# A change to a kernel

A Trainium2 kernel in raw Bass. Each change is traced through the code before it is run; then its result is given, and at the end why.

## The inputs

From the reference program:

~~~python
D_MODEL = 2048
BATCH = 1
SEQ = 256
DEPTH = 1
CTX_LEN = 256
GRID_W = 64
EPS = 1e-6
N_MOD = 6
CONV_DIM = 2048
CONV_WIDTH = 31
DN_HEADS = 16
DN_DK = 128
DN_DV = 128
DN_QK = DN_HEADS * DN_DK
DN_V = DN_HEADS * DN_DV
SHORT_CONV = 5
CHUNK = 64
PEER_HEADS = 8
PEER_KEYS = 128
PEER_EXPERTS = PEER_KEYS * PEER_KEYS
PEER_QDIM = 256
PEER_HALF = PEER_QDIM // 2
PEER_TOPK = 16
PEER_BLOCK = 128
COL_GLU = 2 * CONV_DIM
COL_QKV = 2 * DN_QK + DN_V
COL_Z = DN_V
COL_AB = 4 * DN_HEADS
COL_BR = 2 * D_MODEL
IN_COLS = COL_GLU + COL_QKV + COL_Z + COL_AB + COL_BR
BRANCH_WIDTH = 1024
N_BRANCH = 3
A_HEADS = 8
A_KEY = 128
A_VAL = BRANCH_WIDTH // A_HEADS
A_FDIM = A_HEADS * A_KEY
A_CHUNK = 64
B_HEADS = 8
B_HDIM = BRANCH_WIDTH // B_HEADS
B_CONV = 4
B_C = 8.0
C_HDIM = 64
C_HEADS = BRANCH_WIDTH // C_HDIM
C_GROUPS = 2
C_STATE = 128
C_CONV = 4
C_CHUNK = 128
C_CONV_DIM = BRANCH_WIDTH + 2 * C_GROUPS * C_STATE
IN_COLS_2 = sum(SPLITS)
_first_inputs = second_inputs
def setup_inputs(seed=0):
    out = dict(first_inputs(seed))
    for name, value in second_inputs(seed + 1).items():
        if name != "x":
            out[name + "_2"] = value
    return out
def setup_inputs(seed=0):
    import zlib
    import numpy as np
    out = dict(_drawn_inputs(seed))
    spreads = {}
    factors = {'conv_b': 3.73,
     'conv_ln_g': 2.973,
     'conv_ln_b': 5.666,
     'dn_norm_g': 3.004,
     'ssd_d_2': 28.961}
    for name, (base, spread) in spreads.items():
        noise = np.random.default_rng([zlib.crc32(name.encode()), seed]).standard_normal(out[name].shape)
        drawn = base * np.exp(spread * noise) if base else spread * noise
        out[name] = jnp.asarray(drawn.astype(out[name].dtype))
    for name, factor in factors.items():
        out[name] = (out[name] * factor).astype(out[name].dtype)
    return out
~~~

## The kernel

This version passes the check below. Parts that the changes do not touch are left out, as marked.

~~~python
import concourse.bass as bass
from concourse import mybir
from contextlib import ExitStack
P = 128
D = 2048
KT = D // P
L = 256
EPS = 1e-6
SLOTS = 4
HEADS = 16
SHORT = 5
WIDTH = 31
# ... lines 13 to 31 left out
def flat(ap):
    return ap.rearrange("p s c -> p (s c)")
# ... lines 34 to 37 left out
        sem = lambda name: ctx.enter_context(nc.semaphore(name))
        at = -(-nc.sbuf_base // 32) * 32
        self.arena = sb("arena", [P, 200, L])
        self.rounded = [nc.alloc_sbuf_tensor_at(f"rounded{q}", [P, 4, L], F32R, offset=at + q * 4 * L * 4)
                        for q in range(50)]
# ... lines 43 to 45 left out
        self.ident, self.ones = self.cst[:, 0:P], self.cst[:, P:2 * P]
# ... lines 47 to 49 left out
        self.eps, self.neg_a = sb("eps", [P, 2]), sb("neg_a", [P, 1])
        self.gst = sb("gst", [P, 4, 2])[:]
        self.norm_cols = sb("norm_cols", [P, 48])
        self.ps = [ctx.enter_context(nc.psum_tensor(f"bank{b}", [P, 512], F32)) for b in range(8)]
# ... lines 54 to 59 left out
        self.tile_done, self.tile_out = sem("tile_done"), sem("tile_out")
# ... lines 61 to 66 left out
        self.keys_in = sem("peer_keys_in")
# ... lines 68 to 71 left out
    def sem(self, stage, name):
        if stage not in self.stage_sems:
            taken = self.stage_sems[stage] = []
            def finish():
                self.nc.clear_and_free_semaphores(taken)
                self.nc.all_engine_barrier()
            stage.callback(finish)
        self.stage_sems[stage].append(self.nc.alloc_semaphore(name))
        return self.stage_sems[stage][-1]
    def t(self, slot, n):
        return self.arena[:, slot:slot + n, :]
    def r(self, slot, n):
        return self.rounded[slot // 4][:, slot % 4:slot % 4 + n, :]
# ... lines 85 to 92 left out
    def col(self, name):
        a, b = COL_AT[name]
        return self.cols[:, a:b]
# ... lines 96 to 108 left out
    s0, e0 = k.seq, k.evacs
# ... lines 110 to 183 left out
def split(k, name, src, hi, lo, slots=KT, saves=0):
    with ExitStack() as stage:
        high, low = k.sem(stage, f"{name}_high"), k.sem(stage, f"{name}_low")
        block = stage.enter_context(k.nc.Block())
        @block.scalar
        def _(act):
            if saves:
                act.wait_ge(k.saved, 16 * saves)
            for q in range(0, slots, 4):
                act.activation(k.r(hi + q, 4), k.t(src + q, 4), ACT.Copy).then_inc(high, 1)
        @block.vector
        def _(dve):
            for q in range(0, slots, 4):
                dve.wait_ge(high, q // 4 + 1)
                dve.tensor_tensor(k.r(lo + q, 4), k.t(src + q, 4), k.r(hi + q, 4), ALU.subtract).then_inc(low, 1)
# ... lines 199 to 228 left out
        sem = k.raw_loaded[r] if following is None else k.slot_loaded[r]
# ... lines 230 to 233 left out
    s, e0 = k.raws, k.evacs
# ... lines 235 to 301 left out
        sem = lambda n: k.sem(stage, n)
        cols_in, chunk_in = sem("cols_in"), [sem(f"mod_chunk_in{i}") for i in range(8)]
        silu_done, step, kept, turned, out_done = (sem(f"mod_{s}") for s in ("silu", "step", "kept", "turned", "out"))
# ... lines 305 to 379 left out
        sem = lambda s: k.sem(stage, f"{name}_{s}")
        squared, added, root, inverse, scaled, written = (sem(s) for s in (
            "squared", "added", "root", "inverse", "scaled", "written"))
# ... lines 383 to 416 left out
def grid_conv_side(k):
# ... lines 418 to 422 left out
    sums = [flat(k.t(176 + 2 * a, 2)) for a in range(2)]
# ... lines 424 to 444 left out
    def vector(dve):
# ... lines 446 to 452 left out
        def tap(pair, n, q, a):
# ... lines 454 to 459 left out
            else:
# ... lines 461 to 465 left out
                ins = dve.scalar_tensor_tensor(out=o, in0=i, scalar=w, in1=o, op0=ALU.mult, op1=ALU.add)
            ins.then_inc(step, 1)
        def add_row(g, first, p, j):
# ... lines 469 to 474 left out
            else:
# ... lines 476 to 478 left out
                ins = dve.scalar_tensor_tensor(out=(whole if kt == KT - 1 else sums)[a], in0=rows, scalar=s,
# ... lines 480 to 497 left out
def channel_norm(k, name, tile, tiles, per_sum, n, scale, bias, tmp0, before=None, after=None, beside=None):
    nc = k.nc
    tmp = lambda r: k.t(tmp0 + 2 * r, 2).rearrange("p s c -> p (s c)")[:, 0:n]
    sums = 4 // per_sum
    bank = (lambda r: k.ps[r]) if per_sum == 1 else (lambda r: k.ps[0])
    nafter = 2 if after is not None else 1
    with ExitStack() as stage:
        sem = lambda s: k.sem(stage, f"{name}_{s}")
        activated, squared, summed, root, inverse, scaled = (sem(s) for s in (
            "activated", "squared", "summed", "root", "inverse", "scaled"))
# ... lines 508 to 537 left out
        def _(act):
            with act.Fori(0, tiles // 4) as g:
# ... lines 540 to 542 left out
                for r in range(sums):
                    act.wait_ge(summed, g * sums + (r + 1))
                    act.activation(tmp(r), bank(r * per_sum)[:, 0:n], ACT.Sqrt, bias=bias,
                                   scale=scale).then_inc(root, 1)
                if beside is not None:
                    beside(act, g)
def short_conv(k, dve, step, freed, pairs, tmp):
    taps = [SHORT // 2] + [q for q in range(SHORT) if q != SHORT // 2]
    bufs = len(tmp)
    for p, pair in enumerate(pairs):
        for n, q in enumerate(taps):
            for b, (slot, width, w0, j) in enumerate(pair):
# ... lines 555 to 563 left out
                else:
# ... lines 565 to 567 left out
                    ins = dve.scalar_tensor_tensor(out=o[:, :, a:z], in0=x[:, :, a + s:z + s], scalar=w,
# ... lines 569 to 575 left out
def query_stage(k, w, hi, lo, w_next):
    nc = k.nc
    s, e0 = k.raws, k.evacs
# ... lines 579 to 582 left out
    square = lambda t: k.t(197 + t % 2, 1)[:, 0, :]
    tmp = (192, 174)
    with ExitStack() as stage:
        sem = lambda n: k.sem(stage, f"query_{n}")
        summed, meaned, centred, squared, added, step, silued = (sem(n) for n in (
# ... lines 588 to 622 left out
        def _(act):
            def high(j, q):
                if q == 0:
                    act.wait_ge(k.raw_loaded[j % 2], 16 * ((s + j) // 2) + 16)
                act.wait_ge(k.half_done, 2 * (s + j) + q - 1)
                act.activation(k.staged(0, q), k.raw(j % 2)[:, q * 1024:(q + 1) * 1024], ACT.Copy).then_inc(k.hi_done, 1)
# ... lines 629 to 659 left out
        def _(dve):
            def low(j, q):
                dve.wait_ge(k.hi_done, 2 * (s + j) + q + 1)
                dve.tensor_tensor(k.staged(1, q), k.raw(j % 2)[:, q * 1024:(q + 1) * 1024], k.staged(0, q),
                                  ALU.subtract).then_inc(k.lo_done, 1)
# ... lines 665 to 679 left out
def conv_stage(k, w, following3, scratch):
# ... lines 681 to 685 left out
    square = lambda n: k.t(184 + 2 * (n % 4), 2)
# ... lines 687 to 693 left out
    with ExitStack() as stage:
        sem = lambda n: k.sem(stage, f"conv_{n}")
        tile_ready, tile_kept, ln_root, ln_scaled_first, ln_scaled, ln_done, step, kept = (sem(n) for n in (
            "tile_ready", "tile_kept", "ln_root", "ln_inverse", "ln_scaled", "ln_done", "step", "kept"))
        wab_in, tri_in, product, a_step, v_step, turned, cums, sign_set, rows_turned, rows_kept = (sem(n) for n in (
            "wab_in", "tri_in", "product", "gate_act", "gate_dve", "turned", "cums", "sign_set", "rows_turned", "rows_kept"))
        sq_done, summed, root, inverse, norm_turned, norm_kept, norm_out, split_high, split_low = (sem(n) for n in (
# ... lines 701 to 761 left out
        def _(pe):
            def sums(first, last):
                for n in range(first, last):
                    pe.wait_ge(sq_done, n + 1)
                    wide = 4 if n < HEADS else 2
                    at = 4 * n if n < HEADS else 4 * HEADS + 2 * (n - HEADS)
                    sq = flat(square(n))
                    for c in range(wide):
                        mm = pe.matmul(k.ps[7][:, at + c:at + c + 1], sq[:, c * P:(c + 1) * P], k.ones[:, 0:1],
                                       start=True, stop=True)
                    mm.then_inc(summed, 1)
# ... lines 773 to 823 left out
        def _(act):
# ... lines 825 to 827 left out
            def keep(n):
                p, b = n // 2, n % 2
                slot, width, _w0, j = pairs[p][b]
                act.wait_ge(step, 10 * p + 9 + b)
                act.activation(k.t(slot + width * j, width), k.t(tmp[n % 4], width), ACT.Silu).then_inc(kept, 1)
            def squares(first, last):
                for n in range(first, last):
                    if n >= 4:
                        act.wait_ge(summed, n - 3)
                    if n >= 2 * K_FIRST:
                        act.wait_ge(kept, n - 2 * K_FIRST + 1)
                    if n < HEADS:
                        act.activation(square(n), k.t(80 + 2 * n, 2), ACT.Square).then_inc(sq_done, 1)
                    else:
                        act.activation(square(n)[:, 0:1, :], k.t(160 + n - HEADS, 1), ACT.Square).then_inc(sq_done, 1)
            act.activation(k.rstd[:, 0:L], k.ps[5][:, 0:L], ACT.Sqrt, bias=k.eps[:, 0:1], scale=1.0 / D).then_inc(ln_root, 1)
            for t in range(KT):
                act.wait_ge(ln_scaled, t + 1)
                act.activation(x(t), x(t), ACT.Silu, bias=k.col("ln_b")[:, t:t + 1],
                               scale=k.col("ln_g")[:, t:t + 1]).then_inc(ln_done, 1)
# ... lines 848 to 970 left out
def delta_prepare(k, w, hi, lo, slot_of, following3, scratch):
    nc = k.nc
    s, e0 = k.raws, k.evacs
# ... lines 974 to 979 left out
    turned = flat(k.t(184, 4))
# ... lines 981 to 993 left out
    with ExitStack() as stage:
        sem = lambda n: k.sem(stage, f"prep_{n}")
# ... lines 996 to 1003 left out
        def _(sp):
# ... lines 1005 to 1028 left out
            for j in range(tiles):
                for i in (2 * j - 5, 2 * j - 4):
# ... lines 1031 to 1037 left out
                    for h in at_half(i, 6):
                        sp.wait_ge(masked, h + 1)
                        sp.wait_ge(qg_done, h + 1)
                        sp.dma_start(scratch["aq"][h], aq[h % 2]).then_inc(aq_out[h % 2], 16)
# ... lines 1042 to 1052 left out
        def _(pe):
# ... lines 1054 to 1063 left out
            for i in range(halves):
                j, q = i // 2, i % 2
                if q == 0 and j >= 4:
                    pe.wait_ge(k.tile_out, e0 + j - 3)
# ... lines 1068 to 1079 left out
        def _(act):
            def high(j, q):
                if q == 0:
                    act.wait_ge(k.raw_loaded[j % 2], 16 * ((s + j) // 2) + 16)
                act.wait_ge(k.half_done, 2 * (s + j) + q - 1)
                act.activation(k.staged(0, q), k.raw(j % 2)[:, q * 1024:(q + 1) * 1024], ACT.Copy).then_inc(k.hi_done, 1)
            def evacuate(j):
                act.wait_ge(k.half_done, 2 * (s + j + 1))
                if j == 0:
                    act.wait_ge(k.spilled, 96)
                if j == 32:
# ... lines 1091 to 1097 stand in the diff
                    act.wait_ge(k.spilled, 96)
                if h >= 2:
# ... lines 1100 to 1105 left out
            def differences(h, d):
# ... lines 1107 to 1109 left out
                for c in range(CHUNKS):
                    ins = act.activation(e[h % 2][:, d, c, :], grow[h % 2][:, d, c, :], ACT.Relu,
                                         bias=percol(k.gsum, h, c, d), scale=-1.0)
                if d == 1:
                    ins.then_inc(relu_done, 1)
            def decays(h, d):
                act.wait_ge(relu_done, h + 1)
                for c in range(CHUNKS):
                    ins = act.activation(e[h % 2][:, d, c, :], e[h % 2][:, d, c, :], ACT.Exp,
                                         bias=lnbeta(h, c, d), scale=-1.0)
                if d == 1:
                    ins.then_inc(e_done, 1)
            for i in range(halves):
# ... lines 1123 to 1128 stand in the diff
                for h in at_half(i, 2):
                    row_exp(h)
# ... lines 1131 to 1140 left out
        def _(pool):
# ... lines 1142 to 1152 left out
            for n in range(4):
                clear(n)
                if n == 1:
                    for b in range(2):
                        pool.wait_ge(m_out[b], 16 * 8)
                        pool.wait_ge(attn_done, HEADS)
# ... lines 1159 to 1161 left out
        def _(dve):
            def low(j, q):
                dve.wait_ge(k.hi_done, 2 * (s + j) + q + 1)
                dve.tensor_tensor(k.staged(1, q), k.raw(j % 2)[:, q * 1024:(q + 1) * 1024], k.staged(0, q),
                                  ALU.subtract).then_inc(k.lo_done, 1)
            def differences(h):
# ... lines 1168 to 1170 left out
                for d in range(2):
                    ins = dve.tensor_tensor(e[h % 2][:, d], gsum4[:, :, d, h:h + 1].broadcast_to([P, CHUNKS, P]),
# ... lines 1173 to 1221 left out
            for i in range(halves):
                low(i // 2, i % 2)
# ... lines 1224 to 1239 left out
                        left[0] -= 1
            for _ in range(left[0]):
# ... lines 1242 to 1248 stand in the diff
    flat4 = lambda ap: ap.rearrange("p c t -> p (c t)")
    at = lambda slot, n: flat(k.t(slot, n))
    mat = both(at(16, 4))
    invt = [both(at(20 + 4 * b, 4)) for b in range(2)]
# ... lines 1253 to 1258 stand in the diff
    aq = [at(184 + 4 * b, 4) for b in range(2)]
    attn, qg = ([a[:, 512 * m:512 * m + 512].rearrange("p (d c t) -> p d c t", c=2, d=2) for a in aq] for m in range(2))
    pair = at(192, 2).rearrange("p (m d t) -> p m d t", m=2, d=2)
    state, vn = ([pair[:, m, d, :] for d in range(2)] for m in range(2))
# ... lines 1263 to 1271 stand in the diff
    percol = lambda ap, h, c, d: ap[:, 32 * c + 16 * d + h:32 * c + 16 * d + h + 1]
    quarter = lambda b: slice(32 * b, 32 * b + 32)
    LOW, HIGH = slice(0, 64), slice(64, 128)
    with ExitStack() as stage:
        sem = lambda n: k.sem(stage, f"dn_{n}")
        sem2 = lambda n: [sem(f"{n}{d}") for d in range(2)]
        zeroed, mat_in, y_in = (sem(n) for n in ("invt_zeroed", "matrix_in", "y_in"))
# ... lines 1279 to 1286 stand in the diff
        z5_kept, z6_kept, w_kept = (sem2(n) for n in ("z5_kept", "z6_kept", "w_kept"))
        new_ready, vn_done, snew_ready, s_done = (sem2(n) for n in ("new_ready", "vn_done", "snew_ready", "s_done"))
        block = stage.enter_context(nc.Block())
        @block.sync
        def _(sp):
            def matrix_in(n):
# ... lines 1293 to 1295 left out
                sp.dma_start(mat.rearrange("p d c t -> p (d c t)"), matrix_of(scratch["m"], n)).then_inc(mat_in, 16)
            def inverses_in(n):
# ... lines 1298 to 1300 left out
                for m, (dst, done) in enumerate(((turned, turned_in), (plain, plain_in))):
                    first = 4 * m * P + (n // 8) * 2 * P + (n % 8) * 4
                    src = bass.AP(scratch["inv"].tensor, first * 1024, [[32, P], [32 * 1024, 8], [1, 32]])
                    sp.dma_start(dst[n % 2].rearrange("p d c t -> p (d c) t"), src).then_inc(done[n % 2], 16)
            def values_in(n):
                if n >= 2:
                    sp.wait_ge(tr_ready, n - 1)
                sp.dma_start(flat4(vst[n % 2]), scratch["v"][:, 2 * n:2 * n + 2].rearrange("p s c -> p (s c)")).then_inc(v_in[n % 2], 16)
            def attention_in(n):
                if n >= 2:
                    sp.wait_ge(o_ready, n - 1)
                sp.dma_start(aq[n % 2], scratch["aq"][n]).then_inc(aq_in[n % 2], 16)
# ... lines 1313 to 1320 left out
            for n in range(1, HEADS):
# ... lines 1322 to 1328 left out
                if n == 1:
                    sp.dma_start(k.t(y_slot, 16), scratch["y"]).then_inc(y_in, 16)
        @block.gpsimd
        def _(pool):
# ... lines 1333 to 1336 left out
            for n in range(HEADS):
# ... lines 1338 to 1352 left out
                else:
                    for d in range(2):
                        pool.wait_ge(new_ready[d], 4 * (n - 1))
                    pool.wait_ge(w_ready, n - 1)
# ... lines 1357 to 1367 left out
                from_diagonal(r6, turned[n % 2], (1, 1, 0, 0), r6_set)
        @block.tensor
        def _(pe):
            def turn(n):
# ... lines 1372 to 1376 left out
                for c in range(CHUNKS):
                    pe.transpose(ahead(n, T0)[:, c, :], key(n)[:, c, :], k.ident[:])
                for c in range(CHUNKS):
                    mm = pe.transpose(ahead(n, T1)[:, c, :], vst[n % 2][:, c, :], k.ident[:])
                mm.then_inc(tr_ready, 1)
            def level(out, lhs, rhs, ready):
                for c in range(CHUNKS):
                    mm = pe.matmul(out[:, c, :], lhs[:, c, :], rhs[:, c, :], start=True, stop=True)
                mm.then_inc(ready, 1)
# ... lines 1386 to 1393 stand in the diff
                pe.wait_ge(x5_kept, n + 1)
                if n >= 1:
# ... lines 1396 to 1401 stand in the diff
                pe.wait_ge(d6_set, n + 1)
                pe.wait_ge(y5_kept, n + 1)
                pe.wait_ge(ksc_done, 2 * (n + 1))
                pe.wait_ge(kneg_done, 2 * (n + 1))
                level(ahead(n, X6), n6, d6, x6_ready)
# ... lines 1407 to 1418 stand in the diff
                                       stop=True)
                mm.then_inc(w_ready, 1)
            def new(h, s):
# ... lines 1422 to 1428 left out
                if s == 2:
                    pe.wait_ge(aq_in[h % 2], 16 * (h // 2 + 1))
                    if h > 0:
                        pe.wait_ge(o_kept, 2 * h)
                for d in range(2):
# ... lines 1434 to 1436 left out
                    mm = pe.matmul(bank(S[d])[:, 1, :], invt[h % 2][:, d, c, :], vtok[h % 2][:, c, :], start=True,
                                   stop=(s == 0))
                    if s > 0:
                        mm = pe.matmul(bank(S[d])[:, 1, :], wt[:, d, c, :], state[d], start=False, stop=True)
                    mm.then_inc(new_ready[d], 1)
                if s >= 2:
                    for d in range(2):
                        c = ORDER[d][s]
                        mm = pe.matmul(bank(O[c])[:, 0, :], state[d], qg[h % 2][:, d, c, :], start=(s == 2), stop=False)
                        if s == 2:
                            mm.then_inc(o_ready2[d], 1)
            def old(h, s):
                for d in range(2):
                    c = ORDER[d][s]
                    pe.wait_ge(vn_done[d], 4 * h + s + 1)
                    if s < 3:
                        pe.matmul(bank(S[d])[:, 2, :], ksc[h % 2][:, d, c, :], vn[d], start=True,
                                  stop=True).then_inc(snew_ready[d], 1)
                if s >= 2:
                    for d in range(2):
                        c = ORDER[d][s]
# ... lines 1458 to 1463 stand in the diff
            z5_(0)
            x6_(0)
            z6_(0)
            for h in range(HEADS):
                after = h + 1 < HEADS
# ... lines 1469 to 1471 left out
                if after:
                    x5_(h + 1)
                new(h, 1)
                if after:
                    turn(h + 1)
                old(h, 1)
                if after:
                    y5_(h + 1)
                new(h, 2)
                if after:
                    z5_(h + 1)
# ... lines 1483 to 1492 stand in the diff
                for d in range(2):
                    act.wait_ge(new_ready[d], 4 * h + s + 1)
                    act.copy(vn[d], bank(S[d])[:, 1, :]).then_inc(vn_done[d], 1)
            def values(n):
                act.wait_ge(tr_ready, n + 1)
# ... lines 1498 to 1500 left out
                act.copy(vtok[n % 2], ahead(n, T1)).then_inc(vtok_done, 1)
            def x5_out(n):
# ... lines 1503 to 1505 left out
                act.copy(x5, ahead(n, X5)).then_inc(x5_kept, 1)
            def x6_out(n):
# ... lines 1508 to 1510 left out
                act.copy(x6, ahead(n, X6)).then_inc(x6_kept, 1)
            def z5_out(n):
# ... lines 1513 to 1515 left out
                z = ahead(n, Z5)
                for b in (0, 2):
                    act.copy(invt[n % 2][quarter(b), 0, :, quarter(b + 1)], z[quarter(b), :, quarter(b + 1)])
                act.copy(r6[quarter(2), :, quarter(3)], z[quarter(2), :, quarter(3)]).then_inc(z5_kept[0], 1)
# ... lines 1520 to 1529 stand in the diff
            x6_out(0)
            z6_out(0)
# ... lines 1532 to 1551 stand in the diff
                dve.wait_ge(tr_ready, n + 1)
                for d in range(2):
                    dve.tensor_tensor(dst[:, d], ahead(n, T0), col(table, n, d), ALU.mult).then_inc(done, 1)
            def y5_out(n):
                dve.wait_ge(y5_ready, n + 1)
                dve.wait_ge(d6_set, n + 1)
                y = ahead(n, Y5)
                dve.tensor_copy(d6[quarter(1), :, quarter(0)], y[quarter(1), :, quarter(0)])
                dve.tensor_copy(d6[quarter(2), :, quarter(3)], y[quarter(2), :, quarter(3)]).then_inc(y5_kept, 1)
            def z5_out(n):
# ... lines 1562 to 1564 left out
                z = ahead(n, Z5)
# ... lines 1566 to 1568 left out
            def z6_out(n):
                dve.wait_ge(z6_ready, n + 1)
                dve.tensor_copy(invt[n % 2][HIGH, 1, :, LOW], ahead(n, Z6)[HIGH, :, LOW]).then_inc(z6_kept[1], 1)
            def w_kept_(h):
                dve.wait_ge(w_ready, h + 1)
                for d in range(2):
                    src = side(h, W0 + d)
# ... lines 1576 to 1581 left out
            def new_state(h, s):
                for d in range(2):
                    c = ORDER[d][s]
                    dve.wait_ge(snew_ready[d], 3 * h + s + 1)
                    if s == 0:
                        dve.tensor_copy(state[d], bank(S[d])[:, 2, :]).then_inc(s_done[d], 1)
                    else:
                        dve.wait_ge(s_done[d], 3 * h + s)
                        if s == 2:
                            dve.wait_ge(o_ready2[d], h + 1)
                        dve.scalar_tensor_tensor(out=state[d], in0=state[d], scalar=percol(k.etot, h, c, d),
                                                 in1=bank(S[d])[:, 2, :], op0=ALU.mult, op1=ALU.add).then_inc(s_done[d], 1)
# ... lines 1594 to 1600 stand in the diff
            scaled(0, kneg, k.negegc, kneg_done)
            y5_out(0)
            z5_out(0)
            z6_out(0)
            for h in range(HEADS):
# ... lines 1606 to 1629 stand in the diff
        block = stage.enter_context(k.nc.Block())
        @block.vector
# ... lines 1632 to 1634 left out
def output_stage(k, weights, o_hi, o_lo, br_slot, y_slot, x_slot, following3, x_saved):
    nc = k.nc
    s, e0 = k.raws, k.evacs
    tiles = 48
# ... lines 1639 to 1645 stand in the diff
        x_in, gated, merged, m_high, m_low, x_done, squared, spread, summed, root, inverted, row_ready, scaled, t_high, t_low = (
            sem(n) for n in ("x_in", "gated", "merged", "m_high", "m_low", "x_done", "squared", "prescaled", "summed", "root",
                             "inverted", "row_ready", "scaled", "t_high", "t_low"))
        block = stage.enter_context(nc.Block())
        @block.sync
        def _(sp):
            sp.dma_start(k.t(x_slot, 16), k.i["x"]).then_inc(x_in, 16)
            for j in range(2, tiles):
                sp.wait_ge(k.lo_done, 2 * (s + j - 2) + 2)
                sp.dma_start(k.raw(j % 2), w(j)).then_inc(k.raw_loaded[j % 2], 16)
                if j in (36, 38, 40, 42):
                    c = (j - 36) * 2
                    sp.wait_ge(x_done, KT)
# ... lines 1659 to 1665 stand in the diff
        @block.tensor
        def _(pe):
            def sums(m):
                pe.wait_ge(squared, m + 1)
                for tt in range(2):
                    mm = pe.matmul(k.ps[4 + tt][:, 0:1], tile(SQ, m % 4)[:, tt * P:(tt + 1) * P], k.ones[:, 0:1],
                                   start=(m == 0), stop=(m == KT - 1))
                mm.then_inc(summed, 1)
            def spread_row():
                pe.wait_ge(inverted, 1)
                for tt in range(2):
                    mm = pe.matmul(k.ps[6][:, tt * P:(tt + 1) * P], inverse[:, tt:tt + 1].broadcast_to([P, P]), k.ident[:],
                                   start=True, stop=True)
                mm.then_inc(row_ready, 1)
            for i in range(halves):
                j, q = i // 2, i % 2
                if i == 64:
                    sums(14)
                    sums(15)
                    spread_row()
                if q == 0 and j >= 4:
                    pe.wait_ge(k.tile_out, e0 + j - 3)
# ... lines 1688 to 1706 left out
        def _(act):
            def high(j, q):
                if q == 0:
                    act.wait_ge(k.raw_loaded[j % 2], 16 * ((s + j) // 2) + 16)
                act.wait_ge(k.half_done, 2 * (s + j) + q - 1)
                act.activation(k.staged(0, q), k.raw(j % 2)[:, q * 1024:(q + 1) * 1024], ACT.Copy).then_inc(k.hi_done, 1)
            def merged_high(m):
                act.wait_ge(merged, m + 1)
                act.activation(k.r(M_HI + m, 1), k.t(M_LO + m, 1), ACT.Copy).then_inc(m_high, 1)
            def square(m):
# ... lines 1717 to 1725 left out
            for i in range(halves):
# ... lines 1727 to 1733 left out
                if i == 65:
                    square(15)
                    for tt in range(2):
                        act.wait_ge(summed, KT)
                        act.activation(inverse[:, tt:tt + 1], k.ps[4 + tt][:, 0:1], ACT.Sqrt, bias=k.eps[:, 0:1],
                                       scale=1.0 / D).then_inc(root, 1)
                    prescale(15)
                    for m in range(KT):
                        act.wait_ge(scaled, m // 4 + 1)
                        act.activation(k.r(T_HI + m, 1)[:, 0, :], tile(T_LO, m), ACT.Identity,
                                       bias=k.mod_x[:, 48 + m:49 + m]).then_inc(t_high, 1)
# ... lines 1745 to 1748 left out
        def _(dve):
            def low(j, q):
                dve.wait_ge(k.hi_done, 2 * (s + j) + q + 1)
                dve.tensor_tensor(k.staged(1, q), k.raw(j % 2)[:, q * 1024:(q + 1) * 1024], k.staged(0, q),
                                  ALU.subtract).then_inc(k.lo_done, 1)
# ... lines 1754 to 1792 left out
def expert_input(k, u, hi, lo, q_slot, key_slot, score_slot, w_slot, acts_dram, v):
    nc = k.nc
    s, e0 = k.raws, k.evacs
# ... lines 1796 to 1809 left out
    with ExitStack() as stage:
        sem = lambda n: k.sem(stage, f"peer_{n}")
        scored, copied, step, tail, exp_done, turned, columns, hots, placed, hots_read, kept = (sem(n) for n in (
# ... lines 1813 to 1914 left out
        def _(act):
            def high(t0, g, r, q):
                if q == 0:
                    act.wait_ge(k.raw_loaded[r % 2], g * 32 + (16 * ((s + t0 + r) // 2) + 16))
                act.wait_ge(k.half_done, g * (2 * SLOTS) + (2 * (s + t0 + r) + q - 1))
                act.activation(k.staged(0, q), k.raw(r % 2)[:, q * 1024:(q + 1) * 1024], ACT.Copy).then_inc(k.hi_done, 1)
# ... lines 1921 to 1982 left out
        def _(dve):
            def low(t0, g, r, q):
                dve.wait_ge(k.hi_done, g * (2 * SLOTS) + (2 * (s + t0 + r) + q + 1))
                dve.tensor_tensor(k.staged(1, q), k.raw(r % 2)[:, q * 1024:(q + 1) * 1024], k.staged(0, q),
                                  ALU.subtract).then_inc(k.lo_done, 1)
            count = [0]
            def choose(n):
# ... lines 1990 to 2000 left out
                def after(ins, cost):
# ... lines 2002 to 2106 left out
def expert_output(k, v, act_slot, acts_dram, x_slot, gate, x_saved, following3, sum_slot, scaled_slot):
# ... lines 2108 to 2114 left out
    with ExitStack() as stage:
        added, weighted, a_high, a_low, x_in, kept, kept2, turned = (k.sem(stage, f"expert_{n}") for n in (
            "added", "acts_weighted", "acts_high", "acts_low", "x_in", "tokens0_kept", "tokens1_kept", "turned"))
        ytok = lambda tt: flat(k.t(act_slot + 8 * tt, 8))
        cols_set, squared, square_read, scaled_done = (k.sem(stage, f"expert_{n}") for n in (
# ... lines 2120 to 2123 left out
        square = lambda m: k.t(act_slot + 32 + m % 4, 1)[:, 0, :]
# ... lines 2125 to 2160 left out
        def _(pe):
# ... lines 2162 to 2175 left out
            def sums(m):
                if m == 0:
                    pe.wait_ge(kept2, 4)
                    pe.wait_ge(cols_set, 3)
                pe.wait_ge(squared, m + 1)
                for tt in range(2):
                    mm = pe.matmul(k.ps[6 + tt][:, 0:2], square(m)[:, tt * P:(tt + 1) * P], ones_gains[:, m, :],
                                   start=(m == 0), stop=(m == KT - 1))
                mm.then_inc(square_read, 1)
# ... lines 2185 to 2278 left out
F_AT, BX_AT, Q_AT, I_AT, XBC_AT, ZA_AT, BZ_AT, CZ_AT = 64, 72, 80, 88, 96, 108, 116, 124
GATE_AT = (64, 160, 132)
# ... lines 2281 to 2283 left out
def mixers(k, w, hi, lo, following3, sum_slot, hi_slot, lo_slot, x_saved):
    nc = k.nc
    s, e0 = k.raws, k.evacs
# ... lines 2287 to 2291 left out
    fs, t1s, keys, sums = F_AT, 148, 132, 140
    one = tile(172, 0)
# ... lines 2294 to 2330 left out
    with ExitStack() as stage:
        sem = lambda n: k.sem(stage, f"mix_{n}")
# ... lines 2333 to 2336 left out
        rgw_in, lam_a, lam_v, rg_conv, gated, sig, rg_a, rg_x, rg_r, rg_th, rg_root, rg_u, rg_h, rg_out = (sem(n) for n in (
            "rg_weights_in", "lam_act", "lam_dve", "rg_conv", "rg_gates_ready", "rg_sigmoids", "rg_act", "rg_x", "rg_r",
            "rg_th", "rg_root", "rg_u", "rg_h", "rg_out"))
        masks_in, turned, vtok_done, diff_done, e_done, qk_done, scored, masked, summed, off_ready, off_done, o_ready, o_done = (
            sem(n) for n in ("masks_in", "turned", "vtok_done", "diff_done", "e_done", "qk_done", "scored", "masked",
                             "summed", "off_ready", "off_done", "o_ready", "o_done"))
# ... lines 2343 to 2347 left out
        csquared, csummed, croot, cinverse, cdone, split_high, split_low, gate_done = (sem(n) for n in (
            "c_squared", "c_summed", "c_root", "c_inverse", "c_done", "split_high", "split_low", "gate_sigmoids"))
# ... lines 2350 to 2572 left out
        def _(act):
            def high(j, half):
                if half == 0:
                    act.wait_ge(k.raw_loaded[j % 2], 16 * ((s + j) // 2) + 16)
                act.wait_ge(k.half_done, 2 * (s + j) + half - 1)
                act.activation(k.staged(0, half), k.raw(j % 2)[:, half * 1024:(half + 1) * 1024], ACT.Copy).then_inc(k.hi_done, 1)
# ... lines 2579 to 2611 left out
            def sigmoids(p, b):
# ... lines 2613 to 2616 left out
                for m, (dst, bias) in enumerate(((rs, "ba"), (igs, "bx"))):
                    act.activation(tile(dst, h), k.ps[4 + 2 * (p % 2) + b][:, m * L:(m + 1) * L], ACT.Sigmoid,
                                   bias=k.col(bias)[:, h:h + 1]).then_inc(sig, 1)
# ... lines 2620 to 2630 left out
            def v_kept(first):
# ... lines 2632 to 2641 left out
            def o_kept(first):
# ... lines 2643 to 2750 left out
        def _(dve):
            def low(j, half):
                dve.wait_ge(k.hi_done, 2 * (s + j) + half + 1)
                dve.tensor_tensor(k.staged(1, half), k.raw(j % 2)[:, half * 1024:(half + 1) * 1024], k.staged(0, half),
                                  ALU.subtract).then_inc(k.lo_done, 1)
            def conv(src_slot, dst_slot, first, count, of, taps, bias, step, base):
                for n in range(W):
                    for b in range(count):
# ... lines 2759 to 2763 left out
                        else:
                            dve.wait_ge(step, base + count * (n - 1) + b + 1)
                            ins = dve.scalar_tensor_tensor(out=dst[:, n:L], in0=src[:, 0:L - n], scalar=wt,
# ... lines 2767 to 3037 left out
def branch_outputs(k, w, x_slot, x_saved, gain, out):
# ... lines 3039 to 3044 left out
    gate = lambda b, m: tile(GATE_AT[b], m)
    SQ = 48
    inverse = k.gst[:, 0, :]
    with ExitStack() as stage:
        sem = lambda n: k.sem(stage, f"final_{n}")
        x_in, gated, added, squared, prescaled, summed, root, inverted, row_ready, scaled, stored = (sem(n) for n in (
# ... lines 3051 to 3065 left out
        def _(pe):
            def sums(m):
                pe.wait_ge(squared, m + 1)
                for tt in range(2):
                    mm = pe.matmul(k.ps[4 + tt][:, 0:1], tile(SQ, m % 4)[:, tt * P:(tt + 1) * P], k.ones[:, 0:1],
                                   start=(m == 0), stop=(m == KT - 1))
                mm.then_inc(summed, 1)
# ... lines 3073 to 3096 left out
        def _(act):
            def high(j, q):
                if q == 0:
                    act.wait_ge(k.raw_loaded[j % 2], 16 * ((s + j) // 2) + 16)
                act.wait_ge(k.half_done, 2 * (s + j) + q - 1)
                act.activation(k.staged(0, q), k.raw(j % 2)[:, q * 1024:(q + 1) * 1024], ACT.Copy).then_inc(k.hi_done, 1)
            def square(m):
# ... lines 3104 to 3117 left out
            for tt in range(2):
                act.wait_ge(summed, KT)
                act.activation(inverse[:, tt:tt + 1], k.ps[4 + tt][:, 0:1], ACT.Sqrt, bias=k.eps[:, 0:1],
                               scale=1.0 / D).then_inc(root, 1)
# ... lines 3122 to 3124 left out
        def _(dve):
            def low(j, q):
                dve.wait_ge(k.hi_done, 2 * (s + j) + q + 1)
                dve.tensor_tensor(k.staged(1, q), k.raw(j % 2)[:, q * 1024:(q + 1) * 1024], k.staged(0, q),
                                  ALU.subtract).then_inc(k.lo_done, 1)
# ... lines 3130 to 3152 left out
            dve.wait_ge(root, 2)
            dve.reciprocal(inverse, inverse).then_inc(inverted, 1)
# ... lines 3155 to 3159 left out
def program(nc, inputs, out):
    with ExitStack() as ctx:
        k = Core(nc, ctx, inputs)
        i = inputs
        def one(slot, count):
            return lambda j: k.t(slot, count)[:, bass.ds(j, 1), :].rearrange("p s c -> p (s c)")
        def fixed(slot):
            return lambda kt: k.t(slot + kt, 1)[:, 0, :]
        def rounded(slot):
            return lambda kt: k.r(slot + kt, 1)[:, 0, :]
        x1_saved = nc.dram_tensor("x1_saved", (P, KT, L), F32).ap()
        x2_saved = nc.dram_tensor("x2_saved", (P, KT, L), F32).ap()
        acts_saved = nc.dram_tensor("acts_saved", (P, P, L), F32).ap()
        scratch = {n: nc.dram_tensor(f"delta_{n}", shape, F32).ap() for n, shape in (
            ("v", (P, 32, L)), ("y", (P, KT, L)), ("g", (P, P)), ("norm", (96, P)), ("m", (HEADS * HEAD_GAP,)), ("aq", (HEADS, P, 1024)),
            ("inv", (2 * HEADS * 32 * 1024,)))}
        def keep(slot, count, func=ACT.Copy):
# ... lines 3177 to 3189 left out
        split(k, "split_h", 32, 160, 176)
        linear3(k, "gate", w_in[0:16], 16, rounded(160), rounded(176), "scalar", keep(64, 16, ACT.Sigmoid),
                w_in[16:18], side={"sync": load_taps})
        linear3(k, "glu", w_in[16:32], 16, rounded(160), rounded(176), "vector",
                lambda dve, j, ps: dve.tensor_tensor(one(64, 16)(j), ps, one(64, 16)(j), ALU.mult),
                following=w_in[32:36])
        linear(k, "kv", w_in[32:64], 32, k.hx, 2 * L, "scalar",
               lambda act, j, ps: act.copy(k.t(80, 64)[:, bass.ds(j * 2, 2), :].rearrange("p s c -> p (s c)"), ps),
               side=grid_conv_side(k), following3=w_in[64:66])
        split(k, "split_q", 32, 64, 176)
        query_stage(k, w_in[64:80], rounded(64), rounded(176), i["w_conv_out"])
# ... lines 3201 to 3215 stand in the diff
        mixers(k, w2, rounded(32), rounded(48), wo2[0:2], 80, 32, 48, x2_saved)
        branch_outputs(k, wo2, 32, x2_saved, k.col("final_w"), out)
# ... lines 3218 to 3238 left out
def layouts(v):
# ... lines 3240 to 3243 left out
    z, ab, br = w_in[:, 10240:12288], w_in[:, 12288:12352], w_in[:, 12352:16448]
# ... lines 3245 to 3269 left out
def more_layouts(a, out):
# ... lines 3271 to 3278 left out
    q, f, i_, za, bx, bz, cz, xbc, dt, gates = np.split(
# ... lines 3280 to 3301 left out
~~~

## The check

Each version is built for the chip and then run in the instruction-level simulator with its race detector on. The run must end, and the outputs must be finite and agree with the reference within bounds. A version can fail by a data race, a semaphore race, a deadlock, NaN or inf, wrong values, a read of memory that it has not written, or a refusal by the build. The simulator fills memory that was never written with NaN and refuses most reads of bytes that still belong to an earlier tile.

## Change 1, to the kernel above

~~~diff
--- before.py
+++ after.py
@@ -1091,7 +1091,12 @@
                     for b in range(2):
                         act.wait_ge(m_out[b], 16 * HEADS // 2)
                         act.wait_ge(aq_out[b], 16 * HEADS // 2)
-                act.copy(k.t(slot_of(j), 1)[:, 0, :], k.ps[j % 4][:, 0:L]).then_inc(k.tile_out, 1)
+                act.activation(k.t(slot_of(j), 1)[:, 0, :], k.ps[j % 4][:, 0:L],
+                               ACT.Sigmoid if j >= 32 else ACT.Copy).then_inc(k.tile_out, 1)
+            def gates(q):
+                act.wait_ge(k.tile_out, e0 + 4 * q + 4)
+                x = k.t(slot_of(4 * q), 4)
+                act.activation(x, x, ACT.Sigmoid if q < 4 else ACT.Silu)
             def row_exp(h):
                 act.wait_ge(grow_in[h % 2], 16 * (h // 2 + 1))
                 if h == 0:
@@ -1123,6 +1128,8 @@
                 high(i // 2, i % 2)
                 if i % 2 and i > 1:
                     evacuate(i // 2 - 1)
+                if i % 2 == 0 and 64 < i < 82:
+                    gates(i // 2 - 33)
                 for d in range(2):
                     for h in at_half(i, 2 + d):
                         decays(h, d)
@@ -1242,7 +1249,7 @@
                 next(sub)
     k.raws += tiles
     k.evacs += tiles
-def delta_scan(k, y_slot, gate_slot, z_slot, br_slot, scratch):
+def delta_scan(k, y_slot, gate_slot, z_slot, hi_slot, lo_slot, scratch):
     nc = k.nc
     four = lambda ap: ap.rearrange("p (c t) -> p c t", t=P)
     both = lambda ap: ap.rearrange("p (d c t) -> p d c t", d=2, t=P)
@@ -1253,6 +1260,7 @@
     ksc = [both(at(28 + 4 * b, 4)) for b in range(2)]
     kneg, wt = both(at(36, 4)), both(at(40, 4))
     plain, turned = ([at(44 + 2 * m + b, 1).rearrange("p (d c t) -> p d c t", d=2, t=32) for b in range(2)] for m in range(2))
+    USES = 10
     n5, n6, d5, r5, d6, r6, x5, x6 = (four(at(144 + 2 * m, 2)) for m in range(8))
     vtok = [four(at(176 + 2 * b, 2)) for b in range(2)]
     vst = [four(at(180 + 2 * b, 2)) for b in range(2)]
@@ -1263,9 +1271,12 @@
     key = lambda h: four(flat(k.t(80 + 2 * h, 2)))
     bank = lambda b: four(k.ps[b][:])
     S, O = (0, 1), (2, 3)
-    W0, W1, X5, T0, T1, Y5, Z5, X6, Z6 = range(9)
+    o = lambda h: k.t(lo_slot + h, 1)[:, 0, :]
+    square, root = k.t(194, 1)[:, 0, :], k.t(195, 1)[:, 0, :]
+    W0, W1, X5, T0, T1, Y5, Z5, X6, N, Z6 = range(10)
+    sums = lambda h: k.ps[4 + (USES * (h + 1) + (N if h + 1 < HEADS else W0)) % 4][:, 0:L]
     def side(n, use):
-        return bank(4 + (9 * n + use) % 4)
+        return bank(4 + (USES * n + use) % 4)
     def ahead(n, use):
         return side(n - 1, use)
     col = lambda ap, h, d: ap.rearrange("p (c d h) -> p c d h", c=CHUNKS, d=2)[:, :, d, h:h + 1].broadcast_to([P, CHUNKS, P])
@@ -1279,8 +1290,10 @@
         v_in, aq_in, plain_in, turned_in = (sem2(n) for n in ("v_in", "attn_in", "inverse_in", "inverse_turned_in"))
         n5_set, n6_set, d5_set, r5_set, d6_set, r6_set, invt_set = (sem(n) for n in (
             "n5_set", "n6_set", "d5_set", "r5_set", "d6_set", "r6_set", "invt_set"))
-        tr_ready, ksc_done, kneg_done, vtok_done, w_ready, o_ready, o_kept, gate_done, gated = (sem(n) for n in (
-            "turned", "k_scaled", "k_negated", "v_kept", "w_ready", "o_ready", "o_kept", "gates_done", "gated"))
+        tr_ready, ksc_done, kneg_done, vtok_done, w_ready, o_ready, o_kept, gated = (sem(n) for n in (
+            "turned", "k_scaled", "k_negated", "v_kept", "w_ready", "o_ready", "o_kept", "gated"))
+        squared, summed, rooted, inverted, o_gated, normed, o_high, o_low = (sem(n) for n in (
+            "o_squared", "o_summed", "o_root", "o_root_inverted", "o_gated", "o_normed", "o_high", "o_low"))
         o_ready2 = sem2("o_state_read")
         x5_ready, x5_kept, y5_ready, y5_kept, z5_ready, x6_ready, x6_kept, z6_ready = (sem(n) for n in (
             "x5_ready", "x5_kept", "y5_ready", "y5_kept", "z5_ready", "x6_ready", "x6_kept", "z6_ready"))
@@ -1386,8 +1399,8 @@
             def x5_(n):
                 pe.wait_ge(n5_set, n + 1)
                 pe.wait_ge(d5_set, n + 1)
-                if n >= 1:
-                    pe.wait_ge(x6_kept, n)
+                if n >= 2:
+                    pe.wait_ge(rooted, n - 1)
                 level(ahead(n, X5), n5, d5, x5_ready)
             def y5_(n):
                 pe.wait_ge(r5_set, n + 1)
@@ -1396,6 +1409,7 @@
                     pe.wait_ge(w_kept[1], n)
                 level(ahead(n, Y5), r5, x5, y5_ready)
             def z5_(n):
+                pe.wait_ge(x5_kept, n + 1)
                 level(ahead(n, Z5), x5, r5, z5_ready)
             def x6_(n):
                 pe.wait_ge(n6_set, n + 1)
@@ -1407,12 +1421,12 @@
             def z6_(n):
                 pe.wait_ge(r6_set, n + 1)
                 pe.wait_ge(x6_kept, n + 1)
-                pe.wait_ge(vtok_done, n + 1)
+                pe.wait_ge(y5_kept, n + 1)
                 for d in range(2):
                     pe.wait_ge(z5_kept[d], n + 1)
                 level(ahead(n, Z6), x6, r6, z6_ready)
             def w_(h):
-                pe.wait_ge(y5_kept, h + 1)
+                pe.wait_ge(x6_kept, h + 1)
                 for d in range(2):
                     for c in ORDER[d][1:]:
                         mm = pe.matmul(side(h, W0 + d)[:, c, :], kneg[:, d, c, :], invt[h % 2][:, d, c, :], start=True,
@@ -1458,6 +1472,13 @@
                         mm = pe.matmul(bank(O[c])[:, 0, :], vn[d], attn[h % 2][:, d, c, :], start=False, stop=(s == 3))
                     if s == 3:
                         mm.then_inc(o_ready, 1)
+            def norm_sums(h):
+                pe.wait_ge(squared, h + 1)
+                if h + 2 < HEADS:
+                    pe.wait_ge(vtok_done, h + 3)
+                if h == HEADS - 1:
+                    pe.wait_ge(rooted, h)
+                pe.matmul(sums(h), k.ones[:], square, start=True, stop=True).then_inc(summed, 1)
             x5_(0)
             turn(0)
             y5_(0)
@@ -1483,10 +1504,13 @@
                 old(h, 2)
                 if after:
                     x6_(h + 1)
+                if h > 0:
+                    norm_sums(h - 1)
                 new(h, 3)
                 if after:
                     z6_(h + 1)
                 old(h, 3)
+            norm_sums(HEADS - 1)
         @block.scalar
         def _(act):
             def vnew(h, s):
@@ -1520,10 +1544,19 @@
             def z6_out(n):
                 act.wait_ge(z6_ready, n + 1)
                 act.copy(invt[n % 2][LOW, 0, :, HIGH], ahead(n, Z6)[LOW, :, HIGH]).then_inc(z6_kept[0], 1)
-            def gates(n):
-                slot, func = ((gate_slot, ACT.Sigmoid), (z_slot, ACT.Silu), (br_slot, ACT.Sigmoid))[n // 4]
-                x = k.t(slot + 4 * (n % 4), 4)
-                act.activation(x, x, func).then_inc(gate_done, 1)
+            def squares(h):
+                act.wait_ge(o_kept, 2 * (h + 1))
+                if h > 0:
+                    act.wait_ge(summed, h)
+                act.activation(square, o(h), ACT.Square).then_inc(squared, 1)
+            def roots(h):
+                act.wait_ge(summed, h + 1)
+                if h > 0:
+                    act.wait_ge(normed, h)
+                act.activation(root, sums(h), ACT.Sqrt, bias=k.eps[:, 0:1], scale=1.0 / P).then_inc(rooted, 1)
+            def high(h):
+                act.wait_ge(normed, h + 1)
+                act.activation(k.r(hi_slot + h, 1)[:, 0, :], o(h), ACT.Copy).then_inc(o_high, 1)
             x5_out(0)
             values(0)
             z5_out(0)
@@ -1532,20 +1565,28 @@
             for h in range(HEADS):
                 n = h + 1
                 vnew(h, 0)
+                if h > 0:
+                    squares(h - 1)
                 if n < HEADS:
                     x5_out(n)
                 vnew(h, 1)
                 if n < HEADS:
                     values(n)
-                if h < 12:
-                    gates(h)
+                if h > 1:
+                    high(h - 2)
                 vnew(h, 2)
                 if n < HEADS:
                     z5_out(n)
                     x6_out(n)
+                if h > 0:
+                    roots(h - 1)
                 vnew(h, 3)
                 if n < HEADS:
                     z6_out(n)
+            squares(HEADS - 1)
+            high(HEADS - 2)
+            roots(HEADS - 1)
+            high(HEADS - 1)
         @block.vector
         def _(dve):
             def scaled(n, dst, table, done):
@@ -1594,7 +1635,22 @@
             def outputs(h):
                 dve.wait_ge(o_ready, h + 1)
                 for c in range(2):
-                    dve.tensor_copy(k.t(160 + h, 1)[:, 0, c * P:(c + 1) * P], bank(O[c])[:, 0, :]).then_inc(o_kept, 1)
+                    dve.tensor_copy(o(h)[:, c * P:(c + 1) * P], bank(O[c])[:, 0, :]).then_inc(o_kept, 1)
+            def inverse(h):
+                dve.wait_ge(rooted, h + 1)
+                dve.reciprocal(root, root).then_inc(inverted, 1)
+            def gate(h):
+                dve.wait_ge(squared, h + 1)
+                dve.scalar_tensor_tensor(out=o(h), in0=o(h), scalar=k.col("dn_g"), in1=k.t(z_slot + h, 1)[:, 0, :],
+                                         op0=ALU.mult, op1=ALU.mult).then_inc(o_gated, 1)
+            def normalize(h):
+                dve.wait_ge(inverted, h + 1)
+                dve.wait_ge(o_gated, h + 1)
+                dve.tensor_tensor(o(h), o(h), root, ALU.mult).then_inc(normed, 1)
+            def low(h):
+                dve.wait_ge(o_high, h + 1)
+                dve.tensor_tensor(k.r(lo_slot + h, 1)[:, 0, :], o(h), k.r(hi_slot + h, 1)[:, 0, :],
+                                  ALU.subtract).then_inc(o_low, 1)
             for b in range(2):
                 dve.memset(invt[b].rearrange("p d c t -> p (d c t)"), 0.0).then_inc(zeroed, 1)
             scaled(0, ksc[0], k.kdec, ksc_done)
@@ -1606,24 +1662,37 @@
                 n = h + 1
                 w_kept_(h)
                 new_state(h, 0)
+                if h > 1:
+                    normalize(h - 2)
+                if h > 0:
+                    gate(h - 1)
                 if n < HEADS:
                     scaled(n, ksc[n % 2], k.kdec, ksc_done)
                 new_state(h, 1)
                 if n < HEADS:
                     y5_out(n)
                     scaled(n, kneg, k.negegc, kneg_done)
+                if h > 1:
+                    low(h - 2)
                 new_state(h, 2)
                 if n < HEADS:
                     z5_out(n)
                     z6_out(n)
                 outputs(h)
-                if 5 <= h < 9:
-                    q = h - 5
+                if h > 0:
+                    inverse(h - 1)
+                if 1 <= h < 5:
+                    q = h - 1
                     if q == 0:
                         dve.wait_ge(y_in, 16)
-                    dve.wait_ge(gate_done, q + 1)
                     dve.tensor_tensor(k.t(y_slot + 4 * q, 4), k.t(y_slot + 4 * q, 4), k.t(gate_slot + 4 * q, 4),
                                       ALU.mult).then_inc(gated, 1)
+            normalize(HEADS - 2)
+            gate(HEADS - 1)
+            low(HEADS - 2)
+            inverse(HEADS - 1)
+            normalize(HEADS - 1)
+            low(HEADS - 1)
 def elementwise(k, name, ops):
     with ExitStack() as stage:
         finished = k.sem(stage, f"{name}_finished")
@@ -1639,7 +1708,7 @@
     halves = 2 * tiles
     w = lambda j: weights[j // 16][j % 16]
     tile = lambda slot, j: k.t(slot + j, 1)[:, 0, :]
-    M_HI, M_LO, X1, T_HI, T_LO, SQ, Q = 80, 64, 96, 32, 48, 112, 64
+    M_HI, M_LO, X1, T_HI, T_LO, SQ, Q, KEYS = 96, 64, 80, 32, 48, 112, 64, 104
     inverse = k.gst[:, 0, :]
     with ExitStack() as stage:
         sem = lambda n: k.sem(stage, f"outs_{n}")
@@ -1659,7 +1728,7 @@
                     sp.dma_start(x_saved[:, c:c + 4], k.t(X1 + c, 4)).then_inc(k.saved, 16)
                 if j == 43:
                     sp.wait_ge(k.half_done, 2 * (s + 32))
-                    sp.dma_start(flat(k.t(80, 8)), k.i["peer_keys"]).then_inc(k.keys_in, 16)
+                    sp.dma_start(flat(k.t(KEYS, 8)), k.i["peer_keys"]).then_inc(k.keys_in, 16)
                     sp.dma_start(k.iota, k.i["cst"][:, 256 + 16 * P:256 + 17 * P]).then_inc(k.keys_in, 16)
             load_next(k, sp, None, following3, s + tiles)
             sp.wait_ge(k.saved, 64)
@@ -3201,15 +3270,10 @@
         conv_stage(k, i["w_conv_out"], w_in[80:82], scratch)
         delta_prepare(k, w_in[80:128], rounded(48), rounded(32), lambda j: 112 + j if j < 32 else 32 + j, i["w_dn_out"],
                       scratch)
-        delta_scan(k, 48, 112, 128, 64, scratch)
-        o, z, br = one(160, 16), one(128, 16), one(64, 16)
-        channel_norm(k, "onorm", o, 16, 1, L, 1.0 / P, k.eps[:, 0:1], 16,
-                     after=lambda dve, j: dve.scalar_tensor_tensor(
-                         out=o(j), in0=o(j), scalar=k.col("dn_g"), in1=z(j), op0=ALU.mult, op1=ALU.mult))
-        split(k, "split_o", 160, 176, 160)
+        delta_scan(k, 48, 112, 128, 80, 160, scratch)
         u, v = i["peer_u"], i["peer_v"]
-        output_stage(k, (i["w_dn_out"], i["w_out"], i["peer_w_q"]), 176, 160, 64, 48, 32, u[0:2], x1_saved)
-        expert_input(k, u, rounded(32), rounded(48), 64, 80, 176, 64, acts_saved, v)
+        output_stage(k, (i["w_dn_out"], i["w_out"], i["peer_w_q"]), 80, 160, 64, 48, 32, u[0:2], x1_saved)
+        expert_input(k, u, rounded(32), rounded(48), 64, 104, 176, 64, acts_saved, v)
         w2 = i["w_in_2"]
         expert_output(k, v, 64, acts_saved, 32, k.mod_x[:, 80:96], x1_saved, w2[0:2], 80, 48)
         wo2 = i["w_out_2"]
~~~

### Trace

1. The diff, in order.
- `evacuate` in `delta_prepare`: copy becomes `activation`, Sigmoid for j >= 32. New `gates(q)` rewrites four slots from `slot_of(4 * q)`.
- Loop over `halves`: `gates(i // 2 - 33)` on even i from 66 to 80.
- `delta_scan` signature: `br_slot` leaves; `hi_slot` and `lo_slot` arrive (80, 160).
- `USES = 10`, new use N at index 8, Z6 moves to 9; `o(h)` in slot 160+h, `square` in 194, `root` in 195; `sums(h)` in banks 4 to 7.
- Semaphores: `gate_done` leaves; `squared`, `summed`, `rooted`, `inverted`, `o_gated`, `normed`, `o_high`, `o_low` arrive.
- PE waits: `x5_` trades `x6_kept` for `rooted`; `z5_` gains `x5_kept`; `z6_` trades `vtok_done` for `y5_kept`; `w_` trades `y5_kept` for `x6_kept`.
- PE: `norm_sums` added, called in the loop after `x6_`, and once at the end.
- Scalar: `gates` replaced by `squares`, `roots`, `high`.
- Vector: `inverse`, `gate`, `normalize`, `low`; gating of y moves to 1 <= h < 5 without `gate_done`.
- `output_stage`: M_HI 96, X1 80, KEYS 104; `program` drops `onorm` and `split_o` and passes new slots.

2. Gates in `delta_prepare`. i = 66 gives q = 0, i = 80 gives q = 7. Slots are 112 to 143, as `slot_of` is 112 + j for j < 32. Sigmoid covers 112 to 127 and Silu 128 to 143. Tile 4q+3 must be evacuated: `act.wait_ge(k.tile_out, e0 + 4 * q + 4)`. At i = 66, evacuations up to tile 31 have been issued (i = 65 calls `evacuate(31)`), all earlier in the same queue, so this wait can be met. Tiles 32 to 47 land in 64 to 79 and take Sigmoid directly, replacing the old `br_slot` Sigmoid. Each gate is activated once. The source is PSUM or SBUF and the destination SBUF fp32, which ScalarE may access.

3. Bank map for `side(h, use)`, base 10h mod 4.
- h even: W0 4, W1 5, X5 6, T0 7, T1 4, Y5 5, Z5 6, X6 7, N 4, Z6 5.
- h odd: W0 6, W1 7, X5 4, T0 5, T1 6, Y5 7, Z5 4, X6 5, N 6, Z6 7.
`sums(h-1)` resolves to `side(h, N)`, the bank used by `norm_sums(h - 1)` in trip h. The last, `sums(15)`, is `side(16, W0)`, bank 4.

4. Is each bank free when reused? At h even, W0 in bank 4 follows Z5 of the previous trip, whose readers are closed by `z5_kept` in `z6_`. W1 in bank 5 follows X6, closed by `pe.wait_ge(x6_kept, h + 1)`. Z5 follows X5, closed by the new `x5_kept` wait. Z6 follows Y5, closed by `y5_kept`. N follows T1, and in trip h with T1 of n = h+1 that needs `vtok_done` at h+2; `norm_sums(h - 1)` waits `vtok_done` at (h-1)+3 = h+2. That agrees.

5. X5 in trip h shares a bank with N of trip h-1: h even, X5 in 6 and the previous N in 6; h odd, both in 4. The previous N is `norm_sums(h - 2)`, read by `roots(h - 2)`. With counts from one, its completion is `rooted` = h-1. The call is `x5_(h + 1)`, so n = h+1 and the needed value is n-2. The text has:
`if n >= 2:` / `pe.wait_ge(rooted, n - 1)`
so it asks for `rooted` = h, one more than needed. Can that value arrive?

6. Trip h = 0 by hand. `x5_(1)` skips the wait, since n = 1. `if h > 0: norm_sums(h - 1)` is skipped too. At the end of the trip `summed` = 0 and `rooted` = 0.

7. Trip h = 1 by hand, PE queue in program order: lines 1469 to 1471 (left out), then `x5_(2)`, `new(1, 1)`, `turn(2)`, `old(1, 1)`, `y5_(2)`, `new(1, 2)`, `z5_(2)`, `old(1, 2)`, `x6_(2)`, then `norm_sums(0)`. `x5_(2)` holds the PE at `rooted >= 1`. The only increment of `rooted` is in `roots`, one per call: `act.activation(root, sums(h), ACT.Sqrt, ...).then_inc(rooted, 1)`. The first is `roots(0)`, in Scalar's trip 1, behind `act.wait_ge(summed, h + 1)`, that is `summed >= 1`. The only increment of `summed` is in `norm_sums`, and the first call on the PE stands after `x6_(2)`, behind the blocked wait.

8. Could anything break that circle? The semaphores come from `k.sem(stage, ...)`, are this stage's own, and `clear_and_free_semaphores` runs only when it finishes. The left-out lines 1469 to 1471 lie before `if after: x5_(h + 1)`; the only printed additions of `norm_sums` are after `x6_` and after the loop. The diff adds all calls to that new name, and no hunk touches 1469 to 1471, so none can hide there. PE's reordering concerns only LDWEIGHTS pulled ahead of matmuls; the Trainium skill's TensorE page keeps matmuls in program order, and a wait on the queue is not skipped. PE waits for Scalar and Scalar for PE.

9. The other engines follow. Scalar in trip 1 first stops at `x5_out(2)` in its own order, as X5 of n = 2 is never produced. `roots(0)` lies even further on. The vector engine then stops too, for want of `new_state(1, 1)` inputs. No schedule escapes.

10. Does something fail before trip 1? `squares(0)` waits for `o_kept` 2, written by `outputs(0)` in DVE's trip 0: orderly. `gate(0)` in DVE's trip 1 waits for `squared` 1 before overwriting `o(0)`, closing that read. `o(h)` in 160+h is written by `outputs` before use. Gates of `delta_prepare` reach `delta_scan` across the block end. Whether any left-out line of `delta_prepare` still touches 112 to 143 at i = 66 to 80 is not shown. `y_in` is awaited at DVE's h = 1 and issued by sync at n = 1; the left-out sync lines before it are not judged.

11. Remaining places, briefly. `high(h - 2)` writes slot 78+h (hi 80 + h - 2), while keys live at 80+2n; at h = 2 it writes slot 80, key(0), long since transposed. `low` writes `r(160 + h)` over `o(h)` in place, same elements. `norm_sums` takes `k.ones[:]` and `square`, [128,128] by [128,256], in one bank: legal. M_HI 96 to 111 and X1 80 to 95 in `output_stage`: KEYS 104 to 111 is loaded after `half_done` 2(s+32), past the M_HI readers of tiles 16 to 31. The o high part at 80 to 95 is consumed by tiles 0 to 15; the writes to X1 are by left-out lines.

12. Weighing. The one certain fault is the count in `x5_`: `rooted >= n - 1` at n = 2 asks for a result of a matmul issued later on the same queue. Nothing refused by the build is seen, and the possible races in left-out lines rank below a stop met on every schedule. The forecast is a hang in the second head of `delta_scan`.

Verdict before the run: it deadlocks (chance of passing: 3 in 100).

### Result

The version deadlocked.

~~~text
DeadlockException: Deadlock detected!
simulate(): machine quiescent with 31 timeline(s) still parked — deadlock:
  core 0 I-11039: parked on SemWait { wait: SyncWait { sync_type: semaphore, id: 138, ant_name: Some("dn_n5_set"), wait_mode: sem_ge_imm, wait_value: Some(4), wait_reg: None }, receive_overhead_ns: 0 }
  core 0 I-11281: parked on SemWait { wait: SyncWait { sync_type: semaphore, id: 163, ant_name: Some("dn_x5_ready"), wait_mode: sem_ge_imm, wait_value: Some(3), wait_reg: None }, receive_overhead_ns: 35 }
  core 0 I-11954: parked on SemWait { wait: SyncWait { sync_type: semaphore, id: 155, ant_name: Some("dn_o_root"), wait_mode: sem_ge_imm, wait_value: Some(1), wait_reg: None }, receive_overhead_ns: 29 }
[cut]
~~~

## Trying a fix

Step 7 found it: the `dn_o_root` line, value 1, is `x5_(2)`'s `rooted` wait, and `dn_x5_ready`, value 3, is a wait for the X5 of n = 2, which `x5_(2)` never produces. The `dn_n5_set` waiter likely stands in left-out lines; the message is cut. Step 5's bank arithmetic requires `rooted` n-2.

~~~diff
--- before.py
+++ after.py
@@ -1400,6 +1400,6 @@
                 pe.wait_ge(n5_set, n + 1)
                 pe.wait_ge(d5_set, n + 1)
-                if n >= 2:
-                    pe.wait_ge(rooted, n - 1)
+                if n >= 3:
+                    pe.wait_ge(rooted, n - 2)
                 level(ahead(n, X5), n5, d5, x5_ready)
             def y5_(n):
~~~

With n = h+1 the wait now names `roots(h - 2)`, whose matmul `norm_sums(h - 2)` stands one PE trip earlier, so the circle opens while the shared bank stays guarded. For n = 1 and 2 no earlier sum occupies that bank; its transposed values are covered by the `z5_kept` wait in `z6_`, as `z5_out` follows `values` in Scalar's queue. The final `rooted` wait for 15 can be met. Slot reuse in `output_stage` remains the chief hidden risk, a modest one. Chance of passing: 86 in 100.

The patched version passed the check.

The passing run confirms the cycle in `x5_` and shows that no second fault stood behind it in the simulator; it was not run on a chip. The patch cures the fault with the wait that the bank arithmetic asks, and gives up nothing. For n = 1 and 2 the order rests on the `z5_kept` wait in `z6_`: the pass fits that.

## Why change 1 failed

The deciding rule is in the code: a wait cannot depend on work queued behind it on the same engine. Before the change `x5_` waited for `x6_kept` n, whose matmul `x6_` had issued one trip earlier on the PE, so that wait could be met. With nine uses per head, X5 of n shared its bank with X6 of n - 1, so the same wait guarded it. A chip would hang too; the Trainium skill's page on debugging hangs names unsatisfiable waits as a cause.

The trace in hindsight. The forecast was right, by the true cause. Step 7 decided it, with step 5 supplying the count.

Step 9 is false in part: "The vector engine then stops too, for want of `new_state(1, 1)` inputs". Before that call the vector queue has `scaled(2, ksc[0], ...)`, which waits for `tr_ready` 3, and `turn(2)` stands behind `x5_(2)`; it stops there.

Step 5 left out the first trips: for n = 1 and 2 no N use precedes X5 in its bank, and the last reader is `values(n - 1)`. The order there comes through the `z5_kept` wait in `z6_(n - 1)`, as `z5_out(n - 1)` follows `values(n - 1)` in Scalar's queue; `x5_` has no wait of its own for it.

Steps 8 and 10 leaned on left-out lines and said so. The slot reuse of step 11 stayed open in the failing run; the patched version carries the same slots and passed the simulator.

To carry over. When a reused PSUM bank gets a new reader one trip behind, write out which call's semaphore count guards each reuse, and check that none of the work which this count needs is queued behind the wait on the waiting engine. In the first trips, where the new reader has not run yet, find the last earlier reader of the bank, if there is one, and what orders the reuse after it.
